# A change to a kernel

A Trainium2 kernel in Tile. Each change is traced through the code before it is run; then its result is given, and at the end why.

## The inputs

From the reference program:

~~~python
D_MODEL = 2048
BATCH = 1
SEQ = 256
DEPTH = 1
DEC_BATCH = 1
DEC_SEQ = 32
PAST_LEN = 128
CHUNK = 64
Q_BLOCK = 128
N_MEM = 256
EPS = 1e-6
NEG_INF = -1e30
GLA_HEADS = 4
GLA_DK = 128
GLA_DV = 256
GLA_GATE_RANK = 16
GLA_GATE_NORM = 16.0
DIFF_HEADS = 4
DIFF_DH = 64
DIFF_DV = 128
MEM_HEADS = 4
MEM_DH = 128
REL_BUCKETS = 32
REL_MAX_DIST = 128
D_FF = 5504
GLA_QK = GLA_HEADS * GLA_DK
GLA_V = GLA_HEADS * GLA_DV
DIFF_QK = DIFF_HEADS * 2 * DIFF_DH
DIFF_V = DIFF_HEADS * DIFF_DV
MEM_W = MEM_HEADS * MEM_DH
MIX_WIDTH = GLA_V + DIFF_V + MEM_W
SPLITS = (GLA_QK, GLA_QK, GLA_V, GLA_V, GLA_GATE_RANK, DIFF_QK, DIFF_QK, DIFF_V, MEM_W)
IN_WIDTH = GLA_QK * 2 + GLA_V * 2 + GLA_GATE_RANK + DIFF_QK * 2 + DIFF_V + MEM_W
kernel_name = 'hybrid_gla_diffattn_memory_macaron_step'
_first_inputs = setup_inputs
_narrow_inputs = setup_inputs
~~~

The reference program's inputs, by name, type and shape:

~~~text
x_prompt: float32 [1, 256, 2048]
x_sample: float32 [1, 32, 2048]
mem_prompt: float32 [1, 256, 2048]
cache_diff_k: float32 [1, 1, 128, 4, 128]
cache_diff_v: float32 [1, 1, 128, 4, 128]
state_gla: float32 [1, 1, 4, 128, 256]
cache_mem_k: float32 [1, 1, 256, 4, 128]
cache_mem_v: float32 [1, 1, 256, 4, 128]
rel_bias_table: float32 [32, 4]
norm_ffn1: float32 [1, 2048]
w_ffn1_in: float32 [1, 2048, 11008]
w_ffn1_out: float32 [1, 5504, 2048]
norm_mix: float32 [1, 2048]
w_in: float32 [1, 2048, 5136]
w_gla_g2: float32 [1, 16, 512]
b_gla_g: float32 [1, 512]
gla_out_norm: float32 [1, 256]
diff_q_norm: float32 [1, 64]
diff_k_norm: float32 [1, 64]
diff_lambda: float32 [1, 4, 64]
diff_out_norm: float32 [1, 128]
mem_norm: float32 [1, 2048]
w_mem_kv: float32 [1, 2048, 1024]
mem_q_norm: float32 [1, 128]
mem_k_norm: float32 [1, 128]
w_o: float32 [1, 2048, 2048]
norm_ffn2: float32 [1, 2048]
w_ffn2_in: float32 [1, 2048, 11008]
w_ffn2_out: float32 [1, 5504, 2048]
norm_final: float32 [1, 2048]
~~~

## The kernel

This version passes the check below.

~~~python
import math
from collections import deque
from contextlib import ExitStack
import concourse.bass as bass
import concourse.tile as tile
from concourse import mybir
from concourse.masks import make_identity
from concourse._compat import with_exitstack
F32 = mybir.dt.float32
F32R = mybir.dt.float32r
I32 = mybir.dt.int32
AF = mybir.ActivationFunctionType
ALU = mybir.AluOpType
AX = mybir.AxisListType
PSUM = bass.MemoryType.PSUM
DRAM = bass.MemoryType.DRAM
P = 128
NT = 288
D = 2048
KB = 16
NF = 43
EPS = 1e-6
NEG = -1e30
LAM0 = 0.8 - 0.6 * math.exp(-0.0)
TT = ((0, 128), (128, 128), (256, 32))
ACT_SET = "natural_log_exp_and_others"
C_GQ, C_GK, C_GV, C_GR, C_GLR, C_DQ, C_DK, C_DV, C_MQ = 0, 512, 1024, 2048, 3072, 3088, 3600, 4112, 4624
G_MEM, G_F1, G_MQ, G_MIX, G_F2, G_FIN, G_BG, G_GO, G_DO, G_DQ, G_N = 0, 16, 32, 33, 49, 65, 81, 85, 87, 88, 89
AHEAD = 3
@with_exitstack
def hybrid_step_kernel(
    ctx, tc,
    x_prompt, x_sample, mem_prompt, cache_diff_k, cache_diff_v, state_gla, cache_mem_k, cache_mem_v,
    rel_bias_table, norm_ffn1, w_ffn1_in, w_ffn1_out, norm_mix, w_in, w_gla_g2, b_gla_g, gla_out_norm,
    diff_q_norm, diff_k_norm, diff_lambda, diff_out_norm, mem_norm, w_mem_kv, mem_q_norm, mem_k_norm,
    w_o, norm_ffn2, w_ffn2_in, w_ffn2_out, norm_final, c_mats, c_onehot,
    y_prompt, y_sample, diff_k_prompt, diff_v_prompt, gla_state_prompt, mem_k_prompt, mem_v_prompt,
    diff_k_sample, diff_v_sample, gla_state_sample,
):
    nc = tc.nc
    pe, dve, act, sp = nc.tensor, nc.vector, nc.scalar, nc.sync
    def pool(name, bufs=1, **kw):
        return ctx.enter_context(tc.tile_pool(name=name, bufs=bufs, **kw))
    const = pool("const")
    wsp = pool("wsp", 3)
    wrp = pool("wrp", 4)
    c4p = pool("c4p", 6)
    sqp = pool("sqp", 2)
    smp = pool("smp", 14)
    psm = pool("psm", 2, space=PSUM)
    ps1 = pool("ps1", 2, space=PSUM)
    ps2 = pool("ps2", 1, space=PSUM)
    dram = pool("dram", 1, space=DRAM)
    def c4(name):
        return c4p.tile([P, 1024], F32, tag="c4", name=name)
    def s1(name):
        return ps1.tile([P, 512], F32, tag="s1", name=name)
    def s2(name):
        return ps2.tile([P, 2, 512], F32, tag="s2", name=name)
    def sm(name):
        return smp.tile([P, 32], F32, tag="sm", name=name)
    def sq2(name):
        return sqp.tile([P, 2, NT], F32, tag="sq", name=name)
    def mm(out, lhsT, rhs, start=True, stop=True):
        pe.matmul(out, lhsT, rhs, start=start, stop=stop)
    def tr(out, in_):
        k = in_.shape[0]
        pe.transpose(out, in_, ident[:k, :k])
    def tt(out, a, b, op):
        dve.tensor_tensor(out, a, b, op=op)
    def mul(out, a, b):
        dve.tensor_tensor(out, a, b, op=ALU.mult)
    def ts(out, a, s):
        dve.tensor_scalar(out, a, s, None, op0=ALU.mult)
    def stt(out, a, s, b, op0, op1):
        dve.scalar_tensor_tensor(out, a, s, b, op0=op0, op1=op1)
    def split(hi, lo, src):
        act.copy(hi, src)
        tt(lo, src, hi.bitcast(F32), ALU.subtract)
    def gscale(out, src, g):
        act.activation(out, src, AF.Copy, scale=g)
    def gsplit(hi, lo, src, g):
        gscale(hi, src, g)
        stt(lo, src, g, hi.bitcast(F32), ALU.mult, ALU.subtract)
    def exp_tables():
        act.preload_act_table_set(ACT_SET)
    chunks = []
    def add_group(w, r0, nks, cols, nc_):
        for nk in nks:
            chunks.append((w, r0, nk, cols, nc_))
            r0 += nk * P
    HALVES = ((0, 22), (22, 43))
    def kparts(n):
        return [4] * (n // 4) + ([n % 4] if n % 4 else [])
    def add_ffn(wi, wo):
        F = NF * P
        for a, b in HALVES:
            f = a
            while f < b:
                if f + 1 < b:
                    add_group(wi, 0, [4] * 4, [f * P], 256)
                    add_group(wi, 0, [4] * 4, [F + f * P], 256)
                    f += 2
                else:
                    add_group(wi, 0, [4] * 4, [f * P, F + f * P], 128)
                    f += 1
            for g in range(8):
                add_group(wo, a * P, kparts(b - a), [g * 256], 256)
    MIX = [(k, c, g) for k, c, n in (("dq", C_DQ, 2), ("dk", C_DK, 2), ("mq", C_MQ, 2), ("dv", C_DV, 2),
                                     ("gr", C_GR, 4), ("glr", C_GLR, 1), ("gk", C_GK, 2), ("gq", C_GQ, 2),
                                     ("gv", C_GV, 4)) for g in range(n)]
    for g in range(2):
        add_group(w_mem_kv[0], 0, [2] * 8, [g * 512], 512)
    add_ffn(w_ffn1_in[0], w_ffn1_out[0])
    for kind, c0, g in MIX:
        if kind == "glr":
            add_group(w_in[0], 0, [16], [c0], 16)
        else:
            add_group(w_in[0], 0, [4] * 4, [c0 + g * 256], 256)
    for r0 in (1024, 0):
        for g in range(8):
            add_group(w_o[0], r0, [4] * 2, [g * 256], 256)
    add_ffn(w_ffn2_in[0], w_ffn2_out[0])
    staged, halved = {}, {}
    nxt = [0, 0, 0]
    def load_chunk(i):
        w, r0, nk, cols, nc_ = chunks[i]
        t = wsp.tile([P, 1024], F32, tag="ws", name=f"ws{i}")
        n = nc_ * len(cols)
        v = t[:, :nk * n].rearrange("p (k c) -> p k c", c=n)
        for j, c0 in enumerate(cols):
            sp.dma_start(v[:, :, j * nc_:(j + 1) * nc_],
                         w[r0:r0 + nk * P, c0:c0 + nc_].rearrange("(k p) c -> p k c", p=P))
        staged[i] = t
    def split_chunk(i):
        w, r0, nk, cols, nc_ = chunks[i]
        n = nc_ * len(cols)
        t = staged.pop(i)
        wh = wrp.tile([P, 1024], F32R, tag="wh", name=f"wh{i}")
        wl = wrp.tile([P, 1024], F32R, tag="wl", name=f"wl{i}")
        split(wh[:, :n * nk], wl[:, :n * nk], t[:, :n * nk])
        halved[i] = tuple(a[:, :nk * n].rearrange("p (k c) -> p k c", c=n) for a in (wh, wl))
    def loads_to(i):
        while nxt[0] <= min(i, len(chunks) - 1):
            load_chunk(nxt[0])
            nxt[0] += 1
    def splits_to(i):
        while nxt[1] <= min(i, len(chunks) - 1):
            split_chunk(nxt[1])
            nxt[1] += 1
    def consume():
        i = nxt[2]
        nxt[2] += 1
        a = AHEAD if i >= 6 else 2
        splits_to(i + a)
        loads_to(i + a + 3)
        return chunks[i][2], halved.pop(i)
    class Thread:
        def __init__(self, lag):
            self.q, self.lag, self.ready = deque(), lag, 0
        def add(self, fn, mark=None, lag=None, delay=1, after=None):
            if not self.q:
                self.ready = max(self.ready, nxt[2] + delay)
            self.q.append((fn, mark, self.lag if lag is None else lag, after))
        def can(self):
            return self.q and self.ready <= nxt[2] and (self.q[0][3] is None or self.q[0][3] in done)
        def step(self):
            fn, mark, lag, after = self.q.popleft()
            if after:
                need(after)
            fn()
            self.ready = nxt[2] + lag
            if mark:
                done.add(mark)
        def pipe(self, steps, n, mark=None, lags=None):
            rounds = n + max(age for st in steps for _, age in st)
            for r in range(rounds):
                for k, st in enumerate(steps):
                    todo = [(fn, r - age) for fn, age in st if 0 <= r - age < n]
                    if todo:
                        self.add(lambda todo=todo: [fn(i) for fn, i in todo], lag=lags[k] if lags else None)
            if mark:
                self.add(lambda: None, mark)
    done = set()
    t_main, t_mem, t_diff, t_gla = threads = [Thread(1), Thread(2), Thread(2), Thread(2)]
    def side(most=2):
        for t in threads:
            if most and t.can():
                t.step()
                most -= 1
    def need(mark):
        while mark not in done:
            t = next(t for t in threads if any(x[1] == mark for x in t.q))
            t.step()
    def gemm(nchunk, xs, nblk=2):
        ps = psm.tile([P, 2, 512], F32, tag="m", name=f"m{nxt[2]}")
        k = 0
        for ci in range(nchunk):
            nk, (wh, wl) = consume()
            for part in range(2):
                for b in range(nblk):
                    cs = slice(b * P, (b + 1) * P)
                    o = ps[:, b, :NT]
                    for j in range(nk):
                        xh, xl = xs(k + j)
                        if part == 0:
                            mm(o, wh[:, j, cs], xh, ci == 0 and j == 0, False)
                            mm(o, wh[:, j, cs], xl, False, False)
                        else:
                            mm(o, wl[:, j, cs], xh, False, ci == nchunk - 1 and j == nk - 1)
            k += nk
            if ci < nchunk - 1:
                side()
        return ps
    fstack = [None]
    def open_ffn():
        st = ExitStack()
        fstack[0] = (st, st.enter_context(tc.tile_pool(name=f"h{nxt[2]}", bufs=1)),
                     st.enter_context(tc.tile_pool(name=f"ft{nxt[2]}", bufs=1)))
    def close_ffn():
        fstack[0][0].close()
    open_ffn()
    ft = fstack[0][2]
    gmem = ft.tile([16, P], F32, name="gmem")
    sp.dma_start(gmem, mem_norm.rearrange("o (r c) -> (o r) c", c=P))
    mems = {}
    def load_mem(j, parts=1):
        t = mems[j] = c4(f"mem{j}").rearrange("p (m c) -> p m c", c=512)
        src = mem_prompt[0, :, j * 512:(j + 1) * 512].rearrange("(m p) c -> p m c", p=P)
        n = 512 // parts
        for k in range(parts):
            cs = slice(k * n, (k + 1) * n)
            sp.dma_start(t[:, :, cs], src[:, :, cs])
            if parts > 1:
                loads_to(k)
    load_mem(0, 2)
    load_mem(1)
    loads_to(2)
    xtiles = {}
    def load_x(half, t):
        t0, n = TT[t]
        a = c4(f"x{half}{t}")
        src = x_prompt[0, t0:t0 + n] if t < 2 else x_sample[0]
        sp.dma_start(a[:n, :], src[:, half * 1024:(half + 1) * 1024])
        xtiles[half, t] = a
    garow = ft.tile([17, P], F32, name="garow")
    exp_tables()
    ident = const.tile([P, P], F32, name="ident")
    make_identity(nc, ident)
    ones = const.tile([P, P], F32, name="ones")
    dve.memset(ones, 1.0)
    x_res = const.tile([P, KB, NT], F32, name="x_res")
    uh = const.tile([P, KB, NT], F32R, name="uh")
    ul = const.tile([P, KB, NT], F32R, name="ul")
    acc = const.tile([P, NT], F32, name="acc")
    G = const.tile([P, G_N], F32, name="G")
    dkc = const.tile([P, 4, P], F32, name="dkc")
    dvc = const.tile([P, 512], F32, name="dvc")
    Bx = const.tile([P, 4, 384], F32, name="Bx")
    Bs = const.tile([P, 160], F32, name="Bs")
    lam = const.tile([P, 1], F32, name="lam")
    mkn = ft.tile([P, P], F32, name="mkn")
    gdk = const.tile([P, 64], F32, name="gdk")
    mats = const.tile([P, 544], F32, name="mats")
    bones, tri, smask = mats[:, 0:128], mats[:, 128:256], mats[:, 256:544]
    bcols = bones.rearrange("p (b c) -> p b c", c=64)[:, :, 0]
    def gcol(i):
        return G[:, i:i + 1]
    def rsq(out, src, n, rows=P, scale=1.0, tiles=None):
        w = src.shape[1]
        v, r, t = tiles or (sm(f"rs{k}")[:rows, :w] for k in range(3))
        dve.tensor_scalar(v, src, 1.0 / n, EPS, op0=ALU.mult, op1=ALU.add)
        act.activation(r, v, AF.Ln)
        act.activation(r, r, AF.Exp, scale=-0.5)
        mul(t, v, r)
        stt(t, t, -0.5 * scale, r, ALU.mult, ALU.mult)
        stt(out, t, 1.5 * scale, r, ALU.add, ALU.mult)
    def rsq_all(out, sums, v, n):
        ps = s1("sums")
        mm(ps[:, :NT], ones, sums)
        rsq(out, ps[:, :NT], n, tiles=(v, out, sums))
    T3 = (0, 128, 160)
    def tok_sums(ps, block):
        for t, t0 in enumerate(T3):
            mm(ps[:, t:t + 1], block[:, t0:t0 + P], ones[:, 0:1])
    fresh = [True]
    def prep_sq(i):
        sq = sq2("sq")
        act.activation(sq, x_res[:, 2 * i:2 * i + 2, :], AF.Square)
        if fresh[0]:
            tt(acc, sq[:, 0, :], sq[:, 1, :], ALU.add)
            fresh[0] = False
        else:
            for j in range(2):
                tt(acc, acc, sq[:, j, :], ALU.add)
    def prep_u(i, g0):
        for b in (2 * i, 2 * i + 1):
            gsplit(uh[:, b, :], ul[:, b, :], x_res[:, b, :], gcol(g0 + b))
    Rt = {}
    def later_R(name):
        def f():
            R = const.tile([P, NT], F32, tag="R", name=f"R_{name}")
            rsq_all(R, acc, sq2("rw")[:, 0, :], float(D))
            fresh[0] = True
            Rt[0] = R
        t_main.add(f, f"R_{name}")
    def Rb(n):
        return Rt[0].unsqueeze(1).to_broadcast([P, n, NT])
    hp = fstack[0][1]
    mTh = hp.tile([P, 22, NT], F32R, tag="hh", name="mTh").rearrange("p a t -> p (a t)")[:, :4096]
    mTl = hp.tile([P, 22, NT], F32R, tag="hl", name="mTl").rearrange("p a t -> p (a t)")[:, :4096]
    mTh = mTh.rearrange("p (k m) -> p k m", m=256)
    mTl = mTl.rearrange("p (k m) -> p k m", m=256)
    mss = sm("mss")
    mrs = sm("mrs")
    pt = s1("gT")
    tr(pt[:, :16], gmem)
    act.copy(G[:, :16], pt[:, :16])
    def mem_piece(i):
        j, q = divmod(i, 2)
        for k in range(2):
            kb = 2 * i + k
            ps = s1(f"mt{kb}")[:, :256]
            for m in range(2):
                tr(ps[:, m * P:(m + 1) * P], mems[j][:, m, (2 * q + k) * P:(2 * q + k + 1) * P])
            gsplit(mTh[:, kb, :], mTl[:, kb, :], ps, gcol(G_MEM + kb))
    def mem_squares(j):
        for m in range(2):
            act.activation(mems[j][:, m, :], mems[j][:, m, :], AF.Square, accum_out=mss[:, 4 * m + j:4 * m + j + 1])
    def gains_a():
        pt = s1("gT")
        tr(pt[:, :17], garow)
        act.copy(G[:, 16:33], pt[:, :17])
    def x_step(i):
        half, o = divmod(i, 4)
        ps = s2(f"xt{i}")
        for b in range(2):
            for t, (t0, n) in enumerate(TT):
                c = (2 * o + b) * P
                tr(ps[:, b, t0:t0 + n], xtiles[half, t][:n, c:c + P])
        act.copy(x_res[:, 2 * i:2 * i + 2, :], ps[:, :, :NT])
        prep_u(i, G_F1)
        prep_sq(i)
    mkT_p, mv_p = {}, {}
    def mem_group(g):
        ps = psm.tile([P, 2, 512], F32, tag="m", name=f"mm{g}")
        if g == 0:
            mem_piece(0)
            splits_to(0)
            loads_to(3)
            load_mem(2)
            mem_piece(1)
            splits_to(1)
            loads_to(4)
        for ci in range(8):
            nk, (wh, wl) = consume()
            for part in range(2):
                for m in range(2):
                    ms = slice(m * P, (m + 1) * P)
                    for j in range(nk):
                        k = 2 * ci + j
                        if part == 0:
                            mm(ps[:, m, :], mTh[:, k, ms], wh[:, j, :], k == 0, False)
                            mm(ps[:, m, :], mTl[:, k, ms], wh[:, j, :], False, False)
                        else:
                            mm(ps[:, m, :], mTh[:, k, ms], wl[:, j, :], False, k == 15)
            if g == 0:
                if ci < 6:
                    mem_piece(ci + 2)
                if ci % 2 == 0:
                    mem_squares(ci // 2)
                if ci == 0:
                    load_mem(3)
                for c, h, t in ((1, 0, 0), (2, 0, 1), (2, 0, 2), (3, 1, 0), (5, 1, 1), (6, 1, 2)):
                    if c == ci:
                        load_x(h, t)
                if ci == 3:
                    sp.dma_start(garow[0:16, :], norm_ffn1.rearrange("o (r c) -> (o r) c", c=P))
                    sp.dma_start(garow[16:17, :], mem_q_norm)
                if ci == 6:
                    t_main.add(gains_a)
                    for i in range(8):
                        t_main.add(lambda i=i: x_step(i), f"x{i}")
            if ci < 7:
                side()
        return ps
    def view(name):
        return c4(name).rearrange("p (m c) -> p m c", c=512)
    psk = mem_group(0)
    km = ft.tile([P, 2, 512], F32, tag="km", name="km")
    ks = sm("ks")
    km8 = km.rearrange("p m (h d) -> p (m h) d", d=P)
    def km_r():
        sp.dma_start(mkn, mem_k_norm.partition_broadcast(P))
        dve.reduce_sum(mrs[:, 0:2], mss[:, 0:8].rearrange("p (m j) -> p m j", j=4), axis=AX.X)
        rsq(mrs[:, 2:4], mrs[:, 0:2], float(D))
    def km_0():
        for m in range(2):
            ts(km[:, m, :], psk[:, m, :], mrs[:, 2 + m:3 + m])
    def km_a():
        s = ft.tile([P, 2, 512], F32, tag="kq", name="kq")
        act.activation(s, km, AF.Square)
        dve.reduce_sum(ks[:, 0:8], s.rearrange("p m (h d) -> p (m h) d", d=P), axis=AX.X)
        rsq(ks[:, 8:16], ks[:, 0:8], 128.0)
    def km_b():
        for j in range(8):
            stt(km8[:, j, :], km8[:, j, :], ks[:, 8 + j:9 + j], mkn, ALU.mult, ALU.mult)
        sp.dma_start(mem_k_prompt[0, 0].rearrange("(m p) h d -> p m (h d)", p=P), km)
    def km_c():
        mkT_p[0] = c4("mkT_p").rearrange("p (h m) -> p h m", m=256)
        for g in range(2):
            pv = s1(f"mkt{g}").rearrange("p (h m) -> p h m", m=256)
            for h in range(2):
                for m in range(2):
                    tr(pv[:, h, m * P:(m + 1) * P], km8[:, 4 * m + 2 * g + h, :])
            gscale(mkT_p[0][:, 2 * g:2 * g + 2, :], pv, gcol(G_MQ))
    side()
    t_mem.add(km_r, lag=3)
    t_mem.add(km_0)
    psv = mem_group(1)
    mv_p = view("mv_p")
    def mv_0():
        for m in range(2):
            ts(mv_p[:, m, :], psv[:, m, :], mrs[:, 2 + m:3 + m])
    def mv_1():
        sp.dma_start(mem_v_prompt[0, 0].rearrange("(m p) h d -> p m (h d)", p=P), mv_p)
    need("x7")
    mv_0()
    for f in (mv_1, km_a, km_b, km_c):
        t_mem.add(f, delay=6)
    later_R("ffn1")
    side()
    S = {}
    def lam_a():
        ld = S["ld"] = sq2("ld").rearrange("p a c -> p (a c)")[:, :256]
        sp.dma_start(ld, diff_lambda[0].rearrange("a d -> (a d)").unsqueeze(0).partition_broadcast(P))
        sp.dma_start(gdk, diff_k_norm.partition_broadcast(P))
        sp.dma_start(mats, c_mats[:, 128:672])
    def lam_b():
        l4 = S.pop("ld").rearrange("p (a b d) -> p a b d", a=2, b=2)
        pr = sq2("pr").rearrange("p a c -> p (a c)")[:, :128].rearrange("p (a d) -> p a d", d=64)
        mul(pr, l4[:, :, 0, :], l4[:, :, 1, :])
        lt = S["lt"] = sm("lt")
        dve.reduce_sum(lt[:, 0:2], pr, axis=AX.X)
        act.activation(lt[:, 2:4], lt[:, 0:2], AF.Exp)
        stt(lam, lt[:, 2:3], LAM0, lt[:, 3:4], ALU.add, ALU.subtract)
    def gains_b():
        a = S["grow"] = c4("grow")[:, :P]
        for r, n, src in ((G_MIX, 16, norm_mix), (G_F2, 16, norm_ffn2), (G_FIN, 16, norm_final), (G_BG, 4, b_gla_g),
                          (G_GO, 2, gla_out_norm), (G_DO, 1, diff_out_norm)):
            sp.dma_start(a[r - 33:r - 33 + n, :], src.rearrange("o (r c) -> (o r) c", c=P))
        for c in range(2):
            sp.dma_start(a[G_DQ - 33:G_DQ - 32, c * 64:(c + 1) * 64], diff_q_norm)
    def gains_c():
        pt = s1("gT")
        n = G_N - 33
        tr(pt[:, :n], S.pop("grow")[:n, :])
        act.copy(G[:, 33:], pt[:, :n])
        ts(gcol(G_DO), gcol(G_DO), 1.0 - LAM0)
    def mks_a():
        S["mks"] = view("mks")
        sp.dma_start(S["mks"], cache_mem_k[0, 0].rearrange("(m p) h d -> p m (h d)", p=P))
        S["mv_s"] = view("mv_s")
        sp.dma_start(S["mv_s"], cache_mem_v[0, 0].rearrange("(m p) h d -> p m (h d)", p=P))
    def mks_b(g):
        if g == 0:
            S["mkT_s"] = c4("mkT_s").rearrange("p (h m) -> p h m", m=256)
        pv = s1(f"mks{g}").rearrange("p (h m) -> p h m", m=256)
        for h in range(2):
            for m in range(2):
                tr(pv[:, h, m * P:(m + 1) * P], S["mks"][:, m, (2 * g + h) * P:(2 * g + h + 1) * P])
        gscale(S["mkT_s"][:, 2 * g:2 * g + 2, :], pv, gcol(G_MQ))
    def dks_a():
        S["dks"] = c4("dks")
        sp.dma_start(S["dks"][:, :512], cache_diff_k[0, 0].rearrange("p h d -> p (h d)"))
        sp.dma_start(dvc, cache_diff_v[0, 0].rearrange("p h d -> p (h d)"))
    def dks_b():
        pt_ = s1("dkst")
        for h in range(4):
            tr(pt_[:, h * P:(h + 1) * P], S["dks"][:, h * P:(h + 1) * P])
        gscale(dkc.rearrange("p h k -> p (h k)"), pt_, gcol(G_DQ))
    bias_d = dram.tile([4, 384], F32, name="bias_d")
    def bias_a():
        a = S["oh"] = c4("oh")
        sp.dma_start(a[:32, :384], c_onehot)
        sp.dma_start(a[:32, 384:388], rel_bias_table)
        sp.dma_start(a[:, 800:928], c_mats[:, 0:128])
    def bias_b():
        a = S["oh"]
        ps = s1("brow")
        mm(ps[:4, :384], a[:32, 384:388], a[:32, :384])
        act.copy(a[:4, 400:784], ps[:4, :384])
    def bias_c():
        sp.dma_start(bias_d, S["oh"][:4, 400:784])
    def bias_d_():
        a = S["hank"] = c4("hank").rearrange("p (h c) -> p h c", c=256)
        sp.dma_start(a, bass.AP(bias_d.tensor, bias_d.offset, [[1, P], [384, 4], [1, 256]]))
    def bias_e(g):
        pv = s1(f"bt{g}").rearrange("p (h c) -> p h c", c=256)
        for h in range(2):
            mm(pv[:, h, :], S["oh"][:, 800:928], S["hank"][:, 2 * g + h, :])
        act.copy(Bx[:, 2 * g:2 * g + 2, 128:384], pv)
    def bias_f():
        for h in range(4):
            sp.dma_start(Bs[32 * h:32 * h + 32, :], Bx[0:32, h, 128:288])
    def bias_g():
        dve.memset(Bx[0:64, :, 320:384], NEG)
        dve.tensor_copy(Bx[:, :, 0:128], Bx[:, :, 256:384])
    def wg2_a():
        S["wg2"] = c4("wg2")[:16, :512]
        sp.dma_start(S["wg2"], w_gla_g2[0])
    def s0_a():
        a = S["s0"] = c4("s0_s").rearrange("p (h e) -> p h e", e=256)
        sp.dma_start(a, state_gla[0, 0].rearrange("h d e -> d h e"))
    for f in (lam_a, lam_b, gains_b, gains_c, mks_a, lambda: mks_b(0), lambda: mks_b(1), dks_a, dks_b, bias_a, bias_b, bias_c, bias_d_,
              lambda: bias_e(0), lambda: bias_e(1), bias_f, bias_g):
        t_mem.add(f, lag=4)
    t_mem.add(wg2_a)
    t_mem.add(s0_a, "prep")
    def ffn(tag, mark, g_next, final=False):
        hp, fp = fstack[0][1], fstack[0][2]
        def ft(nm, bufs):
            return fp.tile([P, 2, NT], F32, tag=nm, bufs=bufs, name=f"{nm}_{tag}")
        def u(k):
            return uh[:, k, :], ul[:, k, :]
        for half, (a, b) in enumerate(HALVES):
            hh = hp.tile([P, 22, NT], F32R, tag="hh", name=f"hh{tag}{half}")
            hl = hp.tile([P, 22, NT], F32R, tag="hl", name=f"hl{tag}{half}")
            f = a
            while f < b:
                pair = f + 1 < b
                n = 2 if pair else 1
                ps = gemm(4, u)
                need(mark)
                gs = ft("gs", 1)[:, :n]
                sg = ft("sg", 2)[:, :n]
                mul(gs, ps[:, :n, :NT], Rb(n))
                act.activation(gs, gs, AF.Silu)
                mul(sg, gs, Rb(n))
                if pair:
                    side()
                    ps = gemm(4, u)
                    up = ps[:, :2, :NT]
                else:
                    up = ps[:, 1:2, :NT]
                hm = ft("hm", 1)[:, :n]
                mul(hm, up, sg)
                split(hh[:, f - a:f - a + n, :], hl[:, f - a:f - a + n, :], hm)
                f += n
                if f == NF:
                    exp_tables()
                side()
            for g in range(8):
                ps = gemm(len(kparts(b - a)), lambda k: (hh[:, k, :], hl[:, k, :]))
                xs = x_res[:, 2 * g:2 * g + 2, :]
                if final and half == 1 and g == 7:
                    sq = sq2("sql")
                    last_sq.append(sq)
                    for j in range(2):
                        stt(xs[:, j, :], ps[:, j, :NT], 0.5, xs[:, j, :], ALU.mult, ALU.add)
                        act.activation(sq[:, j, :], xs[:, j, :], AF.Square)
                else:
                    stt(xs, ps[:, :, :NT], 0.5, xs, ALU.mult, ALU.add)
                if half == 1:
                    if final:
                        final_pair(g)
                    else:
                        prep_sq(g)
                        prep_u(g, g_next)
                side()
    ffn("a", "R_ffn1", G_MIX)
    need("prep")
    close_ffn()
    mstack = ExitStack()
    t4p = mstack.enter_context(tc.tile_pool(name="t4p", bufs=8))
    mxp = mstack.enter_context(tc.tile_pool(name="mxp", bufs=1))
    tlp = mstack.enter_context(tc.tile_pool(name="tlp", bufs=2))
    ttp = mstack.enter_context(tc.tile_pool(name="ttp", bufs=3))
    def t4(name, dt=F32):
        return t4p.tile([P, 4, NT], dt, tag="t4", name=name)
    def tL(name):
        return tlp.tile([P, 768], F32, tag="tL", name=name)
    def tT(name):
        return ttp.tile([P, 512], F32, tag="tT", name=name)
    cdh = mxp.tile([P, 8, NT], F32R, name="cdh")
    cdl = mxp.tile([P, 8, NT], F32R, name="cdl")
    aTs = [mxp.tile([P, NT], F32, name=f"aT{i}") for i in range(2)]
    for a in aTs:
        dve.memset(a, 0.0)
    dec = mxp.tile([P, 4, 5], F32, name="dec")
    junk = mxp.tile([P, P], F32, name="junk")
    glr = mxp.tile([16, NT], F32, name="glr")
    rsm = mxp.tile([P, 9], F32, name="rsm")
    rsd = mxp.tile([P, 18], F32, name="rsd")
    osum = mxp.tile([P, 18], F32, name="osum")
    M = {}
    MS = 128 ** -0.5
    def head_sums(thread, key, rhs, n, w, out, scale):
        st = {}
        def a(g):
            if g == 0:
                st["sq"] = {}
            sq = st["sq"][g] = sq2("hsq")
            act.activation(sq, M[key][:, 2 * g:2 * g + 2, :], AF.Square)
        def b():
            ps = s1(f"hs_{key}")
            for g in range(2):
                for j in range(2):
                    h = 2 * g + j
                    for t in range(2):
                        c = (t * 4 + h) * w
                        mm(ps[:, c:c + w], st["sq"][g][:, j, t * P:(t + 1) * P], rhs)
                    mm(ps[32 * h:32 * h + 32, 8 * w:9 * w], st["sq"][g][:, j, 256:288], rhs)
            rsq(out, ps[:, 0:9 * w], n, scale=scale)
        thread.add(lambda: (a(0), a(1)))
        thread.add(b)
    def mem_a(i):
        st = M["mem", i] = {}
        q = M["mq"]
        ps = s2("msc")
        if i < 4:
            for b in range(2):
                mm(ps[:, b, :256], q[:, i, b * P:(b + 1) * P], mkT_p[0][:, i, :])
            st["s"], st["rs"] = ps[:, :, :256], rsm[:, 0:8].rearrange("p (t h) -> p t h", h=4)[:, :, i]
        else:
            for h in range(4):
                mm(ps[32 * h:32 * h + 32, 0, :256], q[:, h, 256:288], S["mkT_s"][:, h, :])
            st["s"], st["rs"] = ps[:, 0:1, :256], rsm[:, 8:9]
    def mem_e(i):
        st = M["mem", i]
        sv, rs = st["s"], st["rs"]
        n = sv.shape[1]
        p = st["p"] = tT("mp")[:, :256 * n].rearrange("p (a m) -> p a m", m=256)
        m = st["m"] = sm("mx")
        dve.reduce_max(m[:, 0:n], sv, axis=AX.X)
        stt(m[:, 2:2 + n], m[:, 0:n], -1.0, rs, ALU.mult, ALU.mult)
        for q in range(n):
            act.activation(p[:, q, :], sv[:, q, :], AF.Exp, bias=m[:, 2 + q:3 + q], scale=rs[:, q:q + 1],
                           accum_out=m[:, 4 + q:5 + q])
    def mem_n(i):
        st = M["mem", i]
        m, p = st["m"], st["p"]
        n = p.shape[1]
        dve.reciprocal(m[:, 6:6 + n], m[:, 4:4 + n])
        for q in range(n):
            ts(p[:, q, :], p[:, q, :], m[:, 6 + q:7 + q])
    def mem_b(i):
        st = M["mem", i]
        n = 2 if i < 4 else 1
        pt_ = s1("mpT")[:, :256 * n]
        pv = pt_.rearrange("p (b q) -> p b q", b=2)
        for mb in range(2):
            for b in range(n):
                tr(pv[:, mb, b * P:(b + 1) * P], st["p"][:, b, mb * P:(mb + 1) * P])
        pT = tT("mpTs")[:, :256 * n]
        act.copy(pT, pt_)
        st["pT"] = pT.rearrange("p (b q) -> p b q", b=2)
    def mem_c(i):
        pT = M.pop(("mem", i))["pT"]
        ps = s1("mo")
        if i < 4:
            for mb in range(2):
                mm(ps[:, :256], mv_p[:, mb, i * P:(i + 1) * P], pT[:, mb, :], mb == 0, mb == 1)
            split(cdh[:, 4 + i, 0:256], cdl[:, 4 + i, 0:256], ps[:, :256])
        else:
            for h in range(4):
                for mb in range(2):
                    mm(ps[:, 32 * h:32 * h + 32], S["mv_s"][:, mb, h * P:(h + 1) * P],
                       pT[:, mb, 32 * h:32 * h + 32], mb == 0, mb == 1)
            split(cdh[:, 4:8, 256:288], cdl[:, 4:8, 256:288], ps[:, :128].rearrange("p (h q) -> p h q", q=32))
    DS = 64 ** -0.5
    def dk_a(t):
        t0, n = TT[t]
        st = M["dkt", t] = {}
        ps = st["ps"] = s1("dkt")
        for h in range(4):
            tr(ps[:n, h * P:(h + 1) * P], M["dk"][:, h, t0:t0 + n])
        sq = tT("dkq")
        act.activation(sq[:n, :], ps[:n, :], AF.Square)
        s = sm("dks")
        dve.reduce_sum(s[:n, 0:8], sq[:n, :].rearrange("p (g d) -> p g d", d=64), axis=AX.X)
        rsq(s[:n, 8:16], s[:n, 0:8], 64.0, rows=n)
        o = st["o"] = tT("dko")
        ov = o[:n, :].rearrange("p (g d) -> p g d", d=64)
        mul(ov, ps[:n, :].rearrange("p (g d) -> p g d", d=64), s[:n, 8:16].unsqueeze(2).to_broadcast([n, 8, 64]))
        mul(ov, ov, gdk[:n, :].unsqueeze(1).to_broadcast([n, 8, 64]))
    def dk_b(t):
        t0, n = TT[t]
        o = M.pop(("dkt", t))["o"]
        dst = diff_k_prompt[0, 0, t0:t0 + n] if t < 2 else diff_k_sample[0, 0]
        sp.dma_start(dst.rearrange("p h d -> p (h d)"), o[:n, :])
        pv = s1("dkb").rearrange("p (h k) -> p h k", k=P)
        for h in range(4):
            tr(pv[:, h, :n], o[:n, h * P:(h + 1) * P])
        gscale(M["dk"][:, :, t0:t0 + n], pv[:, :, :n], gcol(G_DQ))
    def dv_a(t):
        t0, n = TT[t]
        if t == 0:
            M["dvt"] = mxp.tile([P, 3, 512], F32, tag="tk", name="dvt")
        ps = s1("dvt")
        for h in range(4):
            tr(ps[:n, h * P:(h + 1) * P], M["dv"][:, h, t0:t0 + n])
        act.copy(M["dvt"][:n, t, :], ps[:n, :])
    def dv_out():
        sp.dma_start(diff_v_prompt[0, 0].rearrange("(t p) h d -> p t (h d)", p=P), M["dvt"][:, 0:2, :])
        sp.dma_start(diff_v_sample[0, 0].rearrange("p h d -> p (h d)"), M["dvt"][:32, 2, :])
    SEG_P, SEG_S = ((0, 128), (128, 384)), ((0, 160),)
    def diff_a(i):
        st = M["diff", i] = {}
        q, k = M["dq"], M["dk"]
        ps = st["s"] = s2("dsc")
        for c in range(2):
            r = slice(64 * c, 64 * c + 64)
            if i < 4:
                mm(ps[:, c, 0:128], q[r, i, 0:128], k[r, i, 0:128])
                mm(ps[:, c, 128:384], q[r, i, 128:256], k[r, i, 0:256])
                continue
            for h in range(4):
                o = slice(32 * h, 32 * h + 32)
                mm(ps[o, c, 0:128], q[r, h, 256:288], dkc[r, h, :])
                mm(ps[o, c, 128:160], q[r, h, 256:288], k[r, h, 256:288])
    def diff_s(i):
        st = M["diff", i]
        ps = st["s"]
        L = st["L"] = tL("dL")[:, :768 if i < 4 else 320].rearrange("p (c k) -> p c k", c=2)
        m = st["m"] = sm("dm")
        segs = SEG_P if i < 4 else SEG_S
        bias = Bx[:, i, :] if i < 4 else Bs
        ns = len(segs)
        mv = m[:, 0:2 * ns].rearrange("p (c s) -> p c s", s=ns)
        for j, (c0, c1) in enumerate(segs):
            for c in range(2):
                k = j * 8 + i * 2 + c if i < 4 else 16 + c
                stt(L[:, c, c0:c1], ps[:, c, c0:c1], rsd[:, k:k + 1], bias[:, c0:c1], ALU.mult, ALU.add)
            dve.reduce_max(mv[:, :, j:j + 1], L[:, :, c0:c1], axis=AX.X)
        ts(m[:, 4:4 + 2 * ns], m[:, 0:2 * ns], -1.0)
    def diff_e(i):
        st = M["diff", i]
        L, m, segs = st["L"], st["m"], SEG_P if i < 4 else SEG_S
        ns = len(segs)
        for j, (c0, c1) in enumerate(segs):
            for c in range(2):
                k = c * ns + j
                act.activation(L[:, c, c0:c1], L[:, c, c0:c1], AF.Exp, bias=m[:, 4 + k:5 + k],
                               accum_out=m[:, 8 + k:9 + k])
    def diff_n(i):
        st = M["diff", i]
        L, m, segs = st["L"], st["m"], SEG_P if i < 4 else SEG_S
        ns = len(segs)
        dve.reciprocal(m[:, 12:12 + 2 * ns], m[:, 8:8 + 2 * ns])
        ts(m[:, 12 + ns:12 + 2 * ns], m[:, 12 + ns:12 + 2 * ns], lam[:, 0:1])
        for j, (c0, c1) in enumerate(segs):
            ts(L[:, 1, c0:c1], L[:, 1, c0:c1], m[:, 12 + ns + j:13 + ns + j])
            stt(L[:, 0, c0:c1], L[:, 0, c0:c1], m[:, 12 + j:13 + j], L[:, 1, c0:c1], ALU.mult, ALU.subtract)
    def diff_b(i):
        st = M["diff", i]
        a = st["L"][:, 0, :]
        pt_ = s1("daT")
        aT = tT("daTs")
        if i < 4:
            for j in range(3):
                tr(pt_[:, j * P:(j + 1) * P], a[:, j * P:(j + 1) * P])
            act.copy(aT[:, :384], pt_[:, :384])
        else:
            tr(pt_[:, 0:128], a[:, 0:128])
            tr(pt_[:32, 128:256], a[:, 128:160])
            act.copy(aT[:, :128], pt_[:, :128])
            act.copy(aT[:32, 128:256], pt_[:32, 128:256])
        st["aT"] = aT
    def diff_c(i):
        aT = M.pop(("diff", i))["aT"]
        dvt = M["dvt"]
        ps = s1("do").rearrange("p (t d) -> p t d", d=P)
        if i == 0:
            M["od"] = t4("od").rearrange("p a t -> p (a t)").rearrange("p (j d) -> p j d", d=P)
        od = M["od"]
        if i < 4:
            cs = slice(i * P, (i + 1) * P)
            mm(ps[:, 0, :], aT[:, 0:128], dvt[:, 0, cs])
            mm(ps[:, 1, :], aT[:, 128:256], dvt[:, 0, cs], True, False)
            mm(ps[:, 1, :], aT[:, 256:384], dvt[:, 1, cs], False, True)
            js = (i, 4 + i)
        else:
            for h in range(4):
                cs = slice(h * P, (h + 1) * P)
                o = slice(32 * h, 32 * h + 32)
                mm(ps[o, 0, :], aT[:, o], dvc[:, cs], True, False)
                mm(ps[o, 0, :], aT[:32, 128 + 32 * h:160 + 32 * h], dvt[:32, 2, cs], False, True)
            js = (8,)
        for t, j in enumerate(js):
            act.copy(od[:, j, :], ps[:, t, :])
            act.activation(junk, ps[:, t, :], AF.Square, accum_out=osum[:, j:j + 1])
    def od_a():
        od = M["od"]
        rsq(osum[:, 9:18], osum[:, 0:9], 128.0)
        mul(od, od, osum[:, 9:18].unsqueeze(2).to_broadcast([P, 9, P]))
    def od_b(g):
        od = M["od"]
        ps = s1("odt")
        if g < 2:
            for j in range(2):
                for t in range(2):
                    tr(ps[:, (2 * j + t) * P:(2 * j + t + 1) * P], od[:, 4 * t + 2 * g + j, :])
            hs = slice(2 * g, 2 * g + 2)
            gsplit(cdh[:, hs, 0:256], cdl[:, hs, 0:256], ps.rearrange("p (h q) -> p h q", q=256), gcol(G_DO))
        else:
            tr(ps[:, :P], od[:, 8, :])
            gsplit(cdh[:, 0:4, 256:288], cdl[:, 0:4, 256:288], ps[:, :P].rearrange("p (h q) -> p h q", q=32),
                   gcol(G_DO))
    def gla_z(hp_):
        if hp_ == 0:
            M["GB"] = t4("GB")
        ps = s2("gz")
        for j in range(2):
            h = 2 * hp_ + j
            mm(ps[:, j, :NT], S["wg2"][:, h * P:(h + 1) * P], glr)
        for j in range(2):
            h = 2 * hp_ + j
            dve.tensor_scalar(M["GB"][:, h, :], ps[:, j, :NT], gcol(G_BG + h), None, op0=ALU.add)
    def gla_g1():
        s, gb = t4("S"), M["GB"]
        M["S"] = s
        act.activation(s, gb, AF.Abs)
        act.activation(s, s, AF.Exp, scale=-1.0)
    def gla_g2():
        s, gb = M["S"], M["GB"]
        act.activation(s, s, AF.Ln, bias=1.0)
        stt(gb, gb, 0.0, s, ALU.min, ALU.subtract)
    def gla_g3():
        s, gb = M["S"], M["GB"]
        for h in range(4):
            dve.tensor_tensor_scan(s[:, h, :], smask, gb[:, h, :], 0.0, op0=ALU.mult, op1=ALU.add)
        act.activation(gb, s, AF.Exp, scale=1.0 / 16.0)
    def gla_g4():
        gb = M["GB"]
        dve.tensor_copy(dec[:, :, 0:4], gb[:, :, 0:256].rearrange("p h (c t) -> p h c t", t=64)[:, :, :, 63])
        dve.tensor_copy(dec[:, :, 4:5], gb[:, :, 287:288])
    def gla_k1(g):
        s = M["S"][:, 2 * g:2 * g + 2, :]
        e = M["E3", g] = sq2("E3")
        for h in range(2):
            b = s[:, h, 0:256].rearrange("p (c t) -> p c t", t=64)
            tt(e[:, h, 0:256].rearrange("p (c t) -> p c t", t=64),
               b[:, :, 63:64].to_broadcast([P, 4, 64]), b, ALU.subtract)
        tt(e[:, :, 256:288], s[:, :, 287:288].to_broadcast([P, 2, 32]), s[:, :, 256:288], ALU.subtract)
        act.activation(e, e, AF.Exp, scale=1.0 / 16.0)
        act.activation(s, s, AF.Exp, scale=-1.0 / 16.0)
    def gla_k2(g):
        s, k = M["S"][:, 2 * g:2 * g + 2, :], M["gk"][:, 2 * g:2 * g + 2, :]
        mul(s, s, k)
        mul(k, k, M.pop(("E3", g)))
    def gla_kdt(t):
        t0, n = TT[t]
        if t == 0:
            M["kdt"] = mxp.tile([P, 3, 512], F32, tag="tk", name="kdt")
        ps = s1("kdt")
        for h in range(4):
            tr(ps[:n, h * P:(h + 1) * P], M["gk"][:, h, t0:t0 + n])
        act.copy(M["kdt"][:n, t, :], ps[:n, :])
    def gla_v(h):
        raw = M.pop(("gv", h))
        hs = slice(h * 256, (h + 1) * 256)
        ps = s1("gvt")
        for t in range(2):
            for b in range(2):
                tr(ps[:, t * 256 + b * P:t * 256 + (b + 1) * P], raw[:, b, t * P:(t + 1) * P])
        for t in range(2):
            act.copy(M["gvt"][t][:, hs], ps[:, t * 256:(t + 1) * 256])
        ps = s1("gvts")
        for b in range(2):
            tr(ps[:32, b * P:(b + 1) * P], raw[:, b, 256:288])
        act.copy(M["gvt"][2][:32, hs], ps[:32, :256])
    def gla_A(h):
        ke, qe = M["S"], M["GB"]
        ps = s1("gA")
        for t, (t0, n) in enumerate(TT):
            mm(ps[:n, t0:t0 + n], ke[:, h, t0:t0 + n], qe[:, h, t0:t0 + n])
        aT = aTs[h % 2]
        for t in range(2):
            ts_ = slice(t * P, (t + 1) * P)
            dve.copy_predicated(aT[:, ts_], tri.bitcast(I32), ps[:, ts_])
        dve.copy_predicated(aT[:32, 256:288], tri[:32, 0:32].bitcast(I32), ps[:32, 256:288])
        kdt, gvt = M["kdt"], M["gvt"]
        pe_ = s1("gKe")
        for c in (0, 2):
            mm(pe_[:, 128 * c:128 * c + 256], kdt[0:64, c // 2, h * P:(h + 1) * P],
               gvt[c // 2][0:64, h * 256:(h + 1) * 256])
        st = M["st", h] = c4("st").rearrange("p (c e) -> p c e", e=256)
        act.copy(st[:, 0, :], pe_[:, 0:256])
        act.copy(st[:, 2, :], pe_[:, 256:512])
    def gla_B(h):
        st = M["st", h]
        kdt, gvt = M["kdt"], M["gvt"]
        pb = s2("gKo")
        po, pS = pb[:, 0, :], pb[:, 1, :]
        for c in (1, 3):
            mm(po[:, 128 * (c - 1):128 * (c - 1) + 256], kdt[64:128, c // 2, h * P:(h + 1) * P],
               gvt[c // 2][64:128, h * 256:(h + 1) * 256])
        mm(pS[:, :256], kdt[0:32, 2, h * P:(h + 1) * P], gvt[2][0:32, h * 256:(h + 1) * 256])
        stt(st[:, 1, :], st[:, 0, :], dec[:, h, 1:2], po[:, 0:256], ALU.mult, ALU.add)
        stt(st[:, 2, :], st[:, 1, :], dec[:, h, 2:3], st[:, 2, :], ALU.mult, ALU.add)
        stt(st[:, 3, :], st[:, 2, :], dec[:, h, 3:4], po[:, 256:512], ALU.mult, ALU.add)
        ss = M["ss", h] = tT("gss")
        stt(ss[:, :256], S["s0"][:, h, :], dec[:, h, 4:5], pS[:, :256], ALU.mult, ALU.add)
    def gla_C(h):
        st = M.pop(("st", h))
        aT, qe, gvt, s0 = aTs[h % 2], M["GB"], M["gvt"], S["s0"]
        sp.dma_start(gla_state_prompt[0, 0, h], st[:, 3, :])
        sp.dma_start(gla_state_sample[0, 0, h], M.pop(("ss", h))[:, :256])
        ps = s2("go")
        for b in range(2):
            vs = slice(h * 256 + b * P, h * 256 + (b + 1) * P)
            es = slice(b * P, (b + 1) * P)
            mm(ps[:, b, 0:128], gvt[0][:, vs], aT[:, 0:128], True, False)
            mm(ps[:, b, 64:128], st[:, 0, es], qe[:, h, 64:128], False, True)
            mm(ps[:, b, 128:256], gvt[1][:, vs], aT[:, 128:256], True, False)
            mm(ps[:, b, 128:192], st[:, 1, es], qe[:, h, 128:192], False, False)
            mm(ps[:, b, 192:256], st[:, 2, es], qe[:, h, 192:256], False, True)
            mm(ps[:, b, 256:288], gvt[2][0:32, vs], aT[0:32, 256:288], True, False)
            mm(ps[:, b, 256:288], s0[:, h, es], qe[:, h, 256:288], False, True)
        if h % 2 == 0:
            M["O", h // 2] = t4("O")
        O = M["O", h // 2][:, 2 * (h % 2):2 * (h % 2) + 2, :]
        dve.tensor_copy(O, ps[:, :, :NT])
        sq = M["gsq", h] = sq2("gsq")
        act.activation(sq, ps[:, :, :NT], AF.Square)
        tt(sq[:, 0, :], sq[:, 0, :], sq[:, 1, :], ALU.add)
    def silu_r():
        for r in M["sgr"]:
            act.activation(r, r, AF.Silu)
        exp_tables()
    def gla_D(h):
        sq = M.pop(("gsq", h))
        O = M["O", h // 2][:, 2 * (h % 2):2 * (h % 2) + 2, :]
        r = M["gr", h] = tT("gr")[:, :NT]
        rsq_all(r, sq[:, 0, :], sq[:, 1, :], 256.0)
        mul(O, O, M["sgr"][h // 2][:, 2 * (h % 2):2 * (h % 2) + 2, :])
    def gla_E(h):
        r = M.pop(("gr", h))
        if h % 2 == 0:
            M["cat", h // 2] = (t4("gch", F32R), t4("gcl", F32R))
        for b in range(2):
            o = M["O", h // 2][:, 2 * (h % 2) + b, :]
            stt(o, o, gcol(G_GO + b), r, ALU.mult, ALU.mult)
        js = slice(2 * (h % 2), 2 * (h % 2) + 2)
        ch, cl = M["cat", h // 2]
        split(ch[:, js, :], cl[:, js, :], M["O", h // 2][:, js, :])
    later_R("mix")
    def u(k):
        return uh[:, k, :], ul[:, k, :]
    for kind, c0, g in MIX:
        if kind == "glr":
            ps = psm.tile([P, 2, 512], F32, tag="m", name="mglr")
            nk, (wh, wl) = consume()
            for j in range(nk):
                o = ps[:16, 0, :NT]
                mm(o, wh[:, j, :], uh[:, j, :], j == 0, False)
                mm(o, wh[:, j, :], ul[:, j, :], False, False)
                mm(o, wl[:, j, :], uh[:, j, :], False, j == nk - 1)
            mul(glr, ps[:16, 0, :NT], Rt[0][:16, :])
            for f in (lambda: gla_z(0), lambda: gla_z(1), gla_g1, gla_g2):
                t_gla.add(f)
            t_gla.add(gla_g3, "E1")
            t_gla.add(gla_g4)
            side()
            continue
        ps = gemm(4, u)
        need("R_mix")
        pv = ps[:, :, :NT]
        if kind in ("mq", "dq", "dk", "dv", "gk"):
            if g == 0:
                M[kind] = t4(kind)
            mul(M[kind][:, 2 * g:2 * g + 2, :], pv, Rb(2))
        if kind == "gr":
            if g % 2 == 0:
                M.setdefault("sgr", []).append(t4("sgr"))
            raw = M["sgr"][g // 2][:, 2 * (g % 2):2 * (g % 2) + 2, :]
            mul(raw, pv, Rb(2))
        elif kind == "gk" and g == 1:
            for j in range(2):
                t_gla.add(lambda j=j: gla_k1(j))
                t_gla.add(lambda j=j: gla_k2(j), lag=1)
        elif kind == "mq" and g == 1:
            head_sums(t_mem, "mq", ones[:, 0:1], 128.0, 1, rsm, MS)
            t_mem.pipe([[(mem_a, 0), (mem_c, 2), (mem_b, 1), (mem_e, 0)], [(mem_n, 0)]], 5, "mem", lags=(1, 2))
        elif kind == "dq" and g == 1:
            head_sums(t_diff, "dq", bcols, 64.0, 2, rsd, DS)
        elif kind == "dk" and g == 1:
            t_diff.pipe([[(dk_b, 1), (dk_a, 0)]], 3)
        elif kind == "dv" and g == 1:
            for t in range(3):
                t_diff.add(lambda t=t: dv_a(t), lag=1)
            t_diff.pipe([[(diff_a, 0), (diff_c, 2), (diff_b, 1), (diff_s, 0)], [(diff_e, 0)], [(diff_n, 0)]], 5,
                        lags=(1, 1, 2))
            t_diff.add(dv_out, lag=1)
            t_diff.add(od_a)
            for k in range(3):
                t_diff.add(lambda k=k: od_b(k), "diff" if k == 2 else None, lag=1)
        elif kind == "gq":
            need("E1")
            raw = sq2("gqraw")
            mul(raw, pv, Rb(2))
            qe = M["GB"][:, 2 * g:2 * g + 2, :]
            stt(qe, raw, 128 ** -0.5, qe, ALU.mult, ALU.mult)
        elif kind == "gv":
            if g == 0:
                need("mem")
                M["gvt"] = [c4(f"gvt{t}") for t in range(3)]
            raw = M["gv", g] = sq2("gvraw")
            mul(raw, pv, Rb(2))
            def f0(g=g):
                gla_v(g)
                if g:
                    gla_D(g - 1)
            def f1(g=g):
                gla_A(g)
                if g:
                    gla_E(g - 1)
            t_gla.add(f0, lag=1)
            if g == 0:
                for t in range(3):
                    t_gla.add(lambda t=t: gla_kdt(t), lag=1, after="diff")
                t_gla.add(silu_r, lag=0)
            t_gla.add(f1, lag=1)
            t_gla.add(lambda g=g: gla_B(g), lag=1)
            t_gla.add(lambda g=g: gla_C(g), lag=1)
            if g == 3:
                t_gla.add(lambda: gla_D(3), delay=2)
                t_gla.add(lambda: gla_E(3), "gla")
        side()
    for half in range(2):
        if half == 1:
            need("gla")
        for g in range(8):
            if half == 0:
                ps = gemm(2, lambda k: (cdh[:, k, :], cdl[:, k, :]))
            else:
                ps = gemm(2, lambda k: tuple(a[:, k % 4, :] for a in M["cat", k // 4]))
            xs = x_res[:, 2 * g:2 * g + 2, :]
            tt(xs, xs, ps[:, :, :NT], ALU.add)
            if half == 1:
                prep_sq(g)
                prep_u(g, G_F2)
            side()
    mstack.close()
    later_R("ffn2")
    open_ffn()
    Y = {}
    last_sq = []
    def final_pair(g):
        if not Y:
            for t in range(3):
                for hf in range(2):
                    Y[t, hf] = c4(f"y{t}{hf}")
        xp = x_res[:, 2 * g:2 * g + 2, :]
        xg = fstack[0][2].tile([P, 2, NT], F32, tag="sg", bufs=2, name="xg")
        for b in range(2):
            ts(xg[:, b, :], xp[:, b, :], gcol(G_FIN + 2 * g + b))
        if g < 7:
            prep_sq(g)
        hf, c0 = divmod(g * 256, 1024)
        def f():
            ps = s1("yt")
            for t in range(2):
                for b in range(2):
                    tr(ps[:, t * 256 + b * P:t * 256 + (b + 1) * P], xg[:, b, t * P:(t + 1) * P])
            for t in range(2):
                act.copy(Y[t, hf][:, c0:c0 + 256], ps[:, t * 256:(t + 1) * 256])
            ps = s1("yts")
            for b in range(2):
                tr(ps[:, b * P:(b + 1) * P], xg[:, b, 160:288])
            act.copy(Y[2, hf][96:128, c0:c0 + 256], ps[96:128, :256])
        t_main.add(f, f"y{g}", delay=2)
        if g == 6:
            def f7():
                ps = s1("yss0")
                tok_sums(ps, acc)
                act.copy(yr[:, 4:7], ps[:, 0:3])
            t_main.add(f7)
    yr = sm("yr")
    ffn("b", "R_ffn2", None, final=True)
    ps = s1("yss")
    for j in range(2):
        for t, t0 in enumerate(T3):
            mm(ps[:, 4 * j + t:4 * j + t + 1], last_sq[0][:, j, t0:t0 + P], ones[:, 0:1])
    tt(yr[:, 8:11], ps[:, 0:3], yr[:, 4:7], ALU.add)
    tt(yr[:, 8:11], ps[:, 4:7], yr[:, 8:11], ALU.add)
    rsq(yr[:, 0:3], yr[:, 8:11], float(D))
    need("y7")
    for k, (hf, t, parts) in enumerate(((0, 0, 2), (0, 1, 1), (0, 2, 1), (1, 2, 1), (1, 0, 1), (1, 1, 1))):
        rows = slice(0, P) if t < 2 else slice(96, P)
        dst = y_prompt[0, t * P:(t + 1) * P] if t < 2 else y_sample[0]
        n = 1024 // parts
        for c in range(0, 1024, n):
            y = Y[t, hf][rows, c:c + n]
            if k % 2 == 0:
                ts(y, y, yr[rows, t:t + 1])
            else:
                gscale(y, y, yr[rows, t:t + 1])
            sp.dma_start(dst[:, hf * 1024 + c:hf * 1024 + c + n], y)
    close_ffn()
_INS = ['x_prompt', 'x_sample', 'mem_prompt', 'cache_diff_k', 'cache_diff_v', 'state_gla', 'cache_mem_k',
        'cache_mem_v', 'rel_bias_table', 'norm_ffn1', 'w_ffn1_in', 'w_ffn1_out', 'norm_mix', 'w_in', 'w_gla_g2',
        'b_gla_g', 'gla_out_norm', 'diff_q_norm', 'diff_k_norm', 'diff_lambda', 'diff_out_norm', 'mem_norm',
        'w_mem_kv', 'mem_q_norm', 'mem_k_norm', 'w_o', 'norm_ffn2', 'w_ffn2_in', 'w_ffn2_out', 'norm_final']
_OUTS = [(1, 256, 2048), (1, 32, 2048), (1, 1, 256, 4, 128), (1, 1, 256, 4, 128), (1, 1, 4, 128, 256),
         (1, 1, 256, 4, 128), (1, 1, 256, 4, 128), (1, 1, 32, 4, 128), (1, 1, 32, 4, 128), (1, 1, 4, 128, 256)]
def _bucket(rel):
    n = abs(rel)
    b = n
    if n >= 8:
        b = 8 + sum(n >= e for e in (12, 16, 23, 32, 46, 64, 91))
    return b + (16 if rel > 0 else 0)
def _consts():
    import numpy as _np
    m = _np.zeros((128, 672), _np.float32)
    oh = _np.zeros((32, 384), _np.float32)
    for p in range(128):
        m[p, 127 - p] = 1.0
        c = p // 64
        m[p, 128 + 64 * c:192 + 64 * c] = 1.0
        m[p, 256 + p:256 + 64 * (c + 1)] = 1.0
    m[:, 384:672] = 1.0
    for c in (0, 64, 128, 192, 256):
        m[:, 384 + c] = 0.0
    for i in range(383):
        oh[_bucket(i - 255), i] = 1.0
    return m, oh
def kernel(**inputs):
    import numpy as _np
    import concourse.bacc as _bacc
    import concourse.tile as _tile
    from concourse import mybir as _mybir
    from concourse.bass_utils import run_bass_kernel_spmd as _run
    nc = _bacc.Bacc("TRN2", target_bir_lowering=False, num_devices=1, dynamic_dma_scratch_size=1024)
    arrays, args = {}, []
    given = [(name, _np.ascontiguousarray(inputs[name])) for name in _INS]
    for name, a in given + list(zip(("c_mats", "c_onehot"), _consts())):
        arrays[f"in_{name}_dram"] = a
        args.append(nc.dram_tensor(f"in_{name}_dram", a.shape, _mybir.dt.from_np(a.dtype), kind="ExternalInput").ap())
    for i, shape in enumerate(_OUTS):
        args.append(nc.dram_tensor(f"out_{i}_dram", shape, _mybir.dt.float32, kind="ExternalOutput").ap())
    with _tile.TileContext(nc) as tc:
        with tc.manual_schedule():
            hybrid_step_kernel(tc, *args)
    r = _run(nc, [arrays], core_ids=[0])
    return tuple(r.results[0][f"out_{i}_dram"] for i in range(len(_OUTS)))
~~~

## The check

Each version is built for the chip and then run in the instruction-level simulator with its race detector on. The run must end, and the outputs must be finite and agree with the reference within bounds. A version can fail by a data race, a semaphore race, a deadlock, NaN or inf, wrong values, a read of memory that it has not written, or a refusal by the build. The simulator fills memory that was never written with NaN and refuses most reads of bytes that still belong to an earlier tile. Tile gives a tile its slot at its first write; tiles of one tag take their slots in the order in which the code first writes them, while other ready work may be reordered; a deadlock over slots is found when the kernel is built. The race detector takes semaphore waits and drains, with what follows from them, as order. Queue order serves between TensorE's matmuls and transposes, except in the row-tile case below; on another engine it does not order a compute instruction's write after an earlier compute instruction's read, whatever the distance. It also counts as data races, when nothing orders them, two engines on one PSUM bank and 32-partition quadrant, reads included; two matmuls from different row tiles of one tiling mode into one bank and quadrant; and two Pool instructions in which different Q7 cores both read or both write the same 16 partitions, the cores being counted from each operand's start partition. A wait on an engine's compute instruction covers its earlier compute instructions. Most reads of SBUF or PSUM bytes last written under another tensor's name are refused, padding included.

## Change 1, to the kernel above

~~~diff
--- before.py
+++ after.py
@@ -921,9 +921,9 @@
         if h % 2 == 0:
             M["O", h // 2] = t4("O")
         O = M["O", h // 2][:, 2 * (h % 2):2 * (h % 2) + 2, :]
-        dve.tensor_copy(O, ps[:, :, :NT])
         sq = M["gsq", h] = sq2("gsq")
         act.activation(sq, ps[:, :, :NT], AF.Square)
+        act.copy(O, ps[:, :, :NT])
         tt(sq[:, 0, :], sq[:, 0, :], sq[:, 1, :], ALU.add)
     def silu_r():
         for r in M["sgr"]:
@@ -1009,9 +1009,9 @@
             raw = M["gv", g] = sq2("gvraw")
             mul(raw, pv, Rb(2))
             def f0(g=g):
-                gla_v(g)
                 if g:
                     gla_D(g - 1)
+                gla_v(g)
             def f1(g=g):
                 gla_A(g)
                 if g:
~~~

### Trace

1. The diff, hunk by hunk.
- Hunk 1, `gla_C`: the copy of `ps[:, :, :NT]` (tag `s2`, `ps2`, one slot, two banks) into `O` (tag `t4`) moves from VectorE to ScalarE and now follows the `Square` into `sq` (tag `sq`, 2 slots).
- Hunk 2, `f0`: `gla_D(g - 1)` is emitted before `gla_v(g)`. It touches tags `sq` (`gsq`, `gvraw`), `s1` (2 slots: `sums`, `gvt`, `gvts`), `tT` (3 slots: `gr`), `O`, `sgr`, `gvt`.

2. Is `act.copy(O, ps[:, :, :NT])` legal? The source is fp32 PSUM, [128, 2, 288], with a later step of one 2 KiB bank; the output is fp32 SBUF. The Trainium skill, "PSUM — Partial Sum Buffer", lets ScalarE read PSUM. The operand is the same one that the neighbouring `act.activation(sq, ps[:, :, :NT], AF.Square)` reads. The Trainium skill, "ScalarE: Activation LUTs", states that copy is in every table set, so no missing function arises.

3. Bank conflict on "go"? Both readers are now on ScalarE, so the former VectorE/ScalarE pair on these banks is gone. Writers are the 14 matmuls; the copy is a read-after-write that Tile tracks with a semaphore. The next `s2` tile ("gKo" of `gla_B(h+1)`) gets the single slot only at the release of "go", which depends on all accessors, the copy included. Columns 0:128, 128:256, 256:288 are all written by matmuls before the read.

4. Who writes `O` before its reads? `act.copy` writes `M["O", h//2][:, 2*(h%2):+2]`. The first read is `mul(O, O, M["sgr"]...)` in `gla_D(h)` on VectorE, now a cross-engine dependency, which Tile guards. For h=1 and h=3 ScalarE writes blocks 2:4 while VectorE in `gla_E(h-1)` works on blocks 0:2: disjoint SBUF bytes. For h=0 and h=2 this copy is the first write of the `t4` tile. No other `t4` first write lies between the old and new position, so the tag's order holds. The swap puts the first write of `gsq` before that of `O`. Could ScalarE, stalled on the `t4` slot, block that slot's release? The release depends on instructions emitted before `gla_C`, and the only instruction between the positions is the `Square`, which needs an `sq` slot and no `t4` one.

5. Does `gla_D(g-1)` find its inputs? `t_gla` is a queue: f0(g-1), f1, `gla_B`, `gla_C(g-1)`, then f0(g). `M.pop(("gsq", h))` and `M["O", ...]` are set by `gla_C(g-1)`, and `silu_r` is queued at g=0, ahead of f0(1). `gla_D` reads nothing of `gla_v(g)`; `gla_v` reads `M.pop(("gv", h))` and writes `gvt` columns h*256, untouched by `gla_D`. For g=0 `if g:` skips `gla_D`, and f0 is unchanged.

6. Tag `s1`, 2 slots. The order for g=1..3 was gvt, gvts, sums; it is now sums, gvt, gvts. "sums" needs the slot of the tile two back, "gA" of f1(g-1) or a later one from another thread, each written and fully read within one earlier step. "gvt" needs the one before "sums", likewise closed. "gvts" needs the slot of "sums", released after `dve.tensor_scalar(v, src, ...)` in `rsq`, its only reader, emitted earlier. That read waits only on `mm(ps[:, :NT], ones, sums)`. No tile waits on a later instruction.

7. Tag `sq`, 2 slots. f0 allocates nothing in it in either order: `rsq_all(r, sq[:, 0, :], sq[:, 1, :], 256.0)` uses `gsq` as scratch through `tiles=(v, out, sums)`. At f0(g) both `gsq(g-1)` and `gvraw(g)` are live, and both are released inside f0(g). A tile emitted after f0, such as `gvraw(g+1)` or `gsq(g)`, waits on accessors emitted before it in either order. The step count and lags are unchanged, so steps fall at the same points among the `gemm` chunks, and any `sq` tile emitted before f0 sees the same predecessors as before. The last trip queues `gla_D(3)` alone, unchanged.

8. Tag `tT`, 3 slots. `gla_v` takes none, so the sequence "gss", "gr" is the same; "gr" is first written by `act.activation(r, v, AF.Ln)` and read in `gla_E`.

9. Queue cycles in the new f0. TensorE: the sums matmul waits on `tt(sq[:, 0, :], ...)` from `gla_C`, then transposes wait on `mul(raw, pv, Rb(2))`, emitted before f0 was queued. ScalarE: Ln, Exp, then the `gvt` copies. VectorE: `rsq`, then `mul(O, ...)`. Every wait points backward in emission order.

10. Weighing. No arithmetic changes, no space is added, and no slot waits on a later instruction. The riskiest new access is VectorE's `mul(O, O, ...)` on bytes now written by `act.copy(O, ...)`, closed by the tracked read-after-write on tile `O`; next is "gvts" taking the slot of "sums", closed by the `tensor_scalar` read in `rsq`. The version is expected to pass.

Verdict before the run: it passes the check (chance of passing: 92 in 100).

### Result

The version deadlocked.

~~~text
DeadlockException: Deadlock detected!
Tile gsq_12011 (needed by I-12012, InstActivation from kernel.py::925) is waiting for a slot of tag 'sq' of pool 'sqp' (bufs=2); all of that tag's slots are held by gvraw_11837, gvraw_11991.
Tile ws367_12020 (needed by I-12021, InstDMACopy from kernel.py::132) is waiting for a slot of tag 'ws' of pool 'wsp' (bufs=3); all of that tag's slots are held by ws364_11883, ws365_11926, ws366_11965.
If the tiles on a line above must be live at the same time, raise bufs= for their tag or give some of them another tag.
  line 1143, in kernel: with _tile.TileContext(nc) as tc:
~~~

## Trying a fix

Line 925 is the `Square` of `gla_C`; `gsq` finds both `sq` slots held by `gvraw`. At g=0, `f0`, three `gla_kdt`, `silu_r`, `f1` and `gla_B` fill the sides, so `gla_C(0)` follows the `mul` into `gvraw(2)`, with `f0(1)` still queued. The holders are `gvraw(1)` and `gvraw(2)`. Before the change, TensorE could run the six transposes of `gla_v(1)` into two `s1` slots and free `gvraw(1)`. Hunk 2 puts "sums" first: its matmul needs `gsq(0)`, and the transposes stand behind it in queue and in tag `s1`. That closes a cycle; `ws367` is stalled in its wake. One cure is that the transposes again precede "sums". A third `sq` buffer costs 2304 bytes per partition, while the counted tiles leave roughly 2 KB, so restore the order.

~~~diff
--- before.py
+++ after.py
@@ -1010,7 +1010,7 @@
             mul(raw, pv, Rb(2))
             def f0(g=g):
+                gla_v(g)
                 if g:
                     gla_D(g - 1)
-                gla_v(g)
             def f1(g=g):
                 gla_A(g)
~~~

With `gla_v(1)` first, its six transposes need only `gvraw(1)` and two `s1` slots whose readers come earlier; they free a `sq` slot, `Square` runs, and "sums" follows. The same order serves g=2 and g=3. Hunk 1 stays: ScalarE now holds the copy into `O` behind `Square`, but its `t4` slot waits only on earlier steps, at most eight tiles being live. No space is added. The remaining risk is a second stall hidden behind the first; it looks small. Chance of passing: 93 in 100.

The patched version passed the check.

The run confirms that hunk 1 passes by itself, since the patched version is the first kernel plus that hunk; it was not run on a chip. It does not test hunk 2 alone or the byte count given against a third `sq` buffer. The patch cures the fault by restoring the old order of `f0`, adds no order beyond the first kernel's, and gives up hunk 2, the early `gla_D(g - 1)`.

## Why change 1 failed

Two orders close the cycle, each by itself: under `tc.manual_schedule()` the transposes stand behind the "sums" matmul in TensorE's queue, and by the check's own rule tiles of one tag are first written in the order of the code, so "gvt" cannot take its `s1` slot ahead of a "sums" that stands before it. The first kernel was protected by the order inside `f0`: the transposes of `gla_v(g)` read nothing that comes from the waiting `gsq`, so TensorE could run them although they are emitted later.

On a chip. The build stops while the instructions are being ordered, so no program exists and nothing reaches a chip.

The trace in hindsight. The forecast was wrong. Step 7 states that "`gvraw(g+1)` or `gsq(g)`, waits on accessors emitted before it in either order". It assumed that `t_gla` keeps pace with the `gv` groups and never ran the loop. Its count of `gsq(g-1)` and `gvraw(g)` as the tiles live at `f0(g)` leaves out `gvraw(g+1)`: ahead of `f0(1)` the two slots go to `gvraw(1)` and `gvraw(2)`, and `gsq(0)` has none. `side()` takes at most one step of a thread per call, about one call per chunk, and a new `gvraw` is written every four chunks, while g=0 queues eight steps. "The step count and lags are unchanged" held, but a wait on a later-emitted `gla_v` already existed and relied on the order inside `f0`.

Step 6 followed the "sums" matmul no further back than its slot, missing its need of `gsq`, so "No tile waits on a later instruction" is false. Step 9's "Every wait points backward in emission order" and step 10's "no slot waits on a later instruction" repeat the error. Hunk 1, which step 10 took for the riskiest access, held in the patched version.

To carry over. When two calls inside a deferred step are swapped, count for each tag the tiles live at the step's real emission point, including those that the main loop allocates while the thread lags. If a slot is freed only by later-emitted code, check that the swap puts no consumer of the waiting tile where that code must follow it, in an engine's queue or in the slot order of a tag.
